# A change to a kernel

A Trainium2 kernel in Tile for eight cores. Each change is traced through the code before it is run; then its result is given, and at the end why.

## The reference

~~~python
import jax, jax.numpy as jnp
from jax import lax
import numpy as np
D_MODEL = 1024
BATCH = 1
SEQ = 1024
DEPTH = 1
CHUNK = 64
CONV_WIDTH = D_MODEL
CONV_GROUPS = 16
CONV_K = 3
LRU_WIDTH = D_MODEL
LRU_HEADS = 16
LRU_HEAD_DIM = LRU_WIDTH // LRU_HEADS
LRU_CONV_K = 4
LRU_C = 8.0
D_FF = ((-(-8 * D_MODEL // 3)) + 255) // 256 * 256
RMS_EPS = 1e-6
IN_WIDTHS = (CONV_WIDTH, CONV_WIDTH, CONV_WIDTH, LRU_WIDTH, LRU_WIDTH, D_MODEL, D_MODEL)
IN_TOTAL = sum(IN_WIDTHS)
SPLIT_POINTS = tuple(int(v) for v in np.cumsum(IN_WIDTHS)[:-1])
kernel_name = "hybrid_shortconv_rglru_gated_merge"
def rmsnorm(x, g):
    xf = x.astype(jnp.float32)
    var = jnp.mean(xf * xf, axis=-1, keepdims=True)
    return (xf * lax.rsqrt(var + RMS_EPS) * g.astype(jnp.float32)).astype(x.dtype)
def causal_depthwise_conv(x, w, b=None):
    K = w.shape[0]
    S = x.shape[1]
    xp = jnp.pad(x, ((0, 0), (K - 1, 0), (0, 0)))
    y = xp[:, 0:S] * w[0]
    for k in range(1, K):
        y = y + xp[:, k:k + S] * w[k]
    if b is not None:
        y = y + b
    return y
def rg_lru(x, w_a, b_a, w_x, b_x, lam):
    Bsz, S, W = x.shape
    f32 = jnp.float32
    xf = x.astype(f32)
    xh = xf.reshape(Bsz, S, LRU_HEADS, LRU_HEAD_DIM)
    r = jax.nn.sigmoid(jnp.einsum('bshd,hde->bshe', xh, w_a.astype(f32)).reshape(Bsz, S, W) + b_a.astype(f32))
    i = jax.nn.sigmoid(jnp.einsum('bshd,hde->bshe', xh, w_x.astype(f32)).reshape(Bsz, S, W) + b_x.astype(f32))
    log_a = -LRU_C * r * jax.nn.softplus(-lam.astype(f32))
    a = jnp.exp(log_a)
    b = jnp.sqrt(-jnp.expm1(2.0 * log_a)) * (i * xf)
    n_chunks = S // CHUNK
    a_c = a.reshape(Bsz, n_chunks, CHUNK, W)
    b_c = b.reshape(Bsz, n_chunks, CHUNK, W)
    def combine(left, right):
        a_l, b_l = left
        a_r, b_r = right
        return a_l * a_r, a_r * b_l + b_r
    a_cum, h_loc = lax.associative_scan(combine, (a_c, b_c), axis=2)
    def step(h_prev, inp):
        a_cum_k, h_loc_k = inp
        h = h_loc_k + a_cum_k * h_prev[:, None, :]
        return h[:, -1], h
    h0 = jnp.zeros((Bsz, W), f32)
    _, hs = lax.scan(step, h0, (jnp.moveaxis(a_cum, 1, 0), jnp.moveaxis(h_loc, 1, 0)))
    return jnp.moveaxis(hs, 0, 1).reshape(Bsz, S, W).astype(x.dtype)
def setup_float32(seed: int = 0) -> dict:
    key = jax.random.key(0)
    ks = jax.random.split(key, 24)
    f32 = jnp.float32
    nrm = lambda k, shape, fan_in: jax.random.normal(k, shape, f32) * (fan_in ** -0.5)
    x = jax.random.normal(ks[0], (BATCH, SEQ, D_MODEL), f32)
    ln1_g = 1.0 + 0.02 * jax.random.normal(ks[1], (DEPTH, D_MODEL), f32)
    w_in = nrm(ks[2], (DEPTH, D_MODEL, IN_TOTAL), D_MODEL)
    conv_a_w = nrm(ks[3], (DEPTH, CONV_K, CONV_WIDTH), CONV_K)
    conv_b_w = nrm(ks[4], (DEPTH, LRU_CONV_K, LRU_WIDTH), LRU_CONV_K)
    conv_b_b = 0.02 * jax.random.normal(ks[5], (DEPTH, LRU_WIDTH), f32)
    lru_wa = nrm(ks[6], (DEPTH, LRU_HEADS, LRU_HEAD_DIM, LRU_HEAD_DIM), LRU_HEAD_DIM)
    lru_ba = 0.02 * jax.random.normal(ks[7], (DEPTH, LRU_WIDTH), f32)
    lru_wx = nrm(ks[8], (DEPTH, LRU_HEADS, LRU_HEAD_DIM, LRU_HEAD_DIM), LRU_HEAD_DIM)
    lru_bx = 0.02 * jax.random.normal(ks[9], (DEPTH, LRU_WIDTH), f32)
    u = jax.random.uniform(ks[10], (DEPTH, LRU_WIDTH), f32, 0.9, 0.999)
    s = u ** (1.0 / LRU_C)
    lru_lambda = jnp.log(s) - jnp.log1p(-s)
    w_out_a = nrm(ks[11], (DEPTH, CONV_WIDTH, D_MODEL), CONV_WIDTH)
    w_out_b = nrm(ks[12], (DEPTH, LRU_WIDTH, D_MODEL), LRU_WIDTH)
    gate_bias = 0.02 * jax.random.normal(ks[13], (DEPTH, 2, D_MODEL), f32)
    w_o = nrm(ks[14], (DEPTH, D_MODEL, D_MODEL), D_MODEL)
    ln2_g = 1.0 + 0.02 * jax.random.normal(ks[15], (DEPTH, D_MODEL), f32)
    w_ffn_gate = nrm(ks[16], (DEPTH, D_MODEL, D_FF), D_MODEL)
    w_ffn_up = nrm(ks[17], (DEPTH, D_MODEL, D_FF), D_MODEL)
    w_ffn_down = nrm(ks[18], (DEPTH, D_FF, D_MODEL), D_FF)
    final_g = 1.0 + 0.02 * jax.random.normal(ks[19], (D_MODEL,), f32)
    return {"x": x, "ln1_g": ln1_g, "w_in": w_in, "conv_a_w": conv_a_w,
            "conv_b_w": conv_b_w, "conv_b_b": conv_b_b, "lru_wa": lru_wa,
            "lru_ba": lru_ba, "lru_wx": lru_wx, "lru_bx": lru_bx,
            "lru_lambda": lru_lambda, "w_out_a": w_out_a, "w_out_b": w_out_b,
            "gate_bias": gate_bias, "w_o": w_o, "ln2_g": ln2_g,
            "w_ffn_gate": w_ffn_gate, "w_ffn_up": w_ffn_up,
            "w_ffn_down": w_ffn_down, "final_g": final_g}
def reference_float32(x, ln1_g, w_in, conv_a_w, conv_b_w, conv_b_b, lru_wa, lru_ba,
              lru_wx, lru_bx, lru_lambda, w_out_a, w_out_b, gate_bias, w_o,
              ln2_g, w_ffn_gate, w_ffn_up, w_ffn_down, final_g):
    for l in range(DEPTH):
        h = rmsnorm(x, ln1_g[l])
        proj = h @ w_in[l]
        b_a, c_a, x_a, x_b, g_b, gate_a_logit, gate_b_logit = jnp.split(proj, SPLIT_POINTS, axis=-1)
        y_a = b_a * causal_depthwise_conv(c_a * x_a, conv_a_w[l])
        u_b = causal_depthwise_conv(x_b, conv_b_w[l], conv_b_b[l])
        y_b = rg_lru(u_b, lru_wa[l], lru_ba[l], lru_wx[l], lru_bx[l], lru_lambda[l])
        y_b = y_b * jax.nn.gelu(g_b)
        merged = (jax.nn.sigmoid(gate_a_logit + gate_bias[l, 0]) * (y_a @ w_out_a[l])
                  + jax.nn.sigmoid(gate_b_logit + gate_bias[l, 1]) * (y_b @ w_out_b[l]))
        x = x + merged @ w_o[l]
        h = rmsnorm(x, ln2_g[l])
        x = x + (jax.nn.silu(h @ w_ffn_gate[l]) * (h @ w_ffn_up[l])) @ w_ffn_down[l]
    return rmsnorm(x, final_g)
_drawn_inputs = setup_float32
def setup_float32(seed=0):
    import zlib
    import numpy as np
    out = dict(_drawn_inputs(seed))
    spreads = {}
    factors = {'ln1_g': 2.743,
     'lru_ba': 59.662,
     'lru_bx': 54.703,
     'gate_bias': 8.0,
     'ln2_g': 12.072,
     'final_g': 8.047,
     'conv_b_b': 4.791}
    for name, (base, spread) in spreads.items():
        noise = np.random.default_rng([zlib.crc32(name.encode()), seed]).standard_normal(out[name].shape)
        drawn = base * np.exp(spread * noise) if base else spread * noise
        out[name] = __import__('jax').numpy.asarray(drawn.astype(out[name].dtype))
    for name, factor in factors.items():
        out[name] = (out[name] * factor).astype(out[name].dtype)
    return out
def setup_inputs():
    return {k: jnp.asarray(v).astype(jnp.bfloat16) for k, v in setup_float32(0).items()}
def reference(**inputs):
    out = reference_float32(**{k: v.astype(jnp.float32) for k, v in inputs.items()})
    return jax.tree.map(lambda v: v.astype(jnp.bfloat16), out)
~~~

## The kernel

This version passes the check below.

~~~python
from concourse import bass, mybir
from concourse.libnrt import (
    PhysicalAddress,
    get_dma_mask_from_physical,
    logical_to_physical_core_id,
)
from concourse.kernels.custom_comms.operand import DstId, remote_transfer
from concourse.masks import make_identity
BF = mybir.dt.bfloat16
F32 = mybir.dt.float32
ACTF = mybir.ActivationFunctionType
ALU = mybir.AluOpType
D = 1024
S = 1024
P = 128
KB = 8
DFF2 = 1408
JB = 11
EPS = 1e-6
MESH = ("core_b", "hbm")
def input_shard_spec():
    return {
        "x": (None, "core_a", None),
        "conv_a_w": (None, None, MESH),
        "conv_b_w": (None, None, MESH),
        "conv_b_b": (None, MESH),
        "lru_wa": (None, MESH, None, None),
        "lru_ba": (None, MESH),
        "lru_wx": (None, MESH, None, None),
        "lru_bx": (None, MESH),
        "lru_lambda": (None, MESH),
        "gate_bias": (None, None, MESH),
        "w_ffn_gate": (None, None, "hbm"),
        "w_ffn_up": (None, None, "hbm"),
        "w_ffn_down": (None, "hbm", None),
    }
def _phys(arm, r):
    base = arm.logical - arm.logical % 8
    return logical_to_physical_core_id(base + r, arm.node_id_4, trn_type="TRN2")
def _split(mask, n, taken=0):
    free = [e for e in range(16) if (mask & ~taken) >> e & 1][:n]
    assert len(free) == n
    return sum(1 << e for e in free)
def kernel(tc, ins, outs):
    nc = tc.nc
    out = outs[0]
    V, A, G, T, SY = nc.vector, nc.scalar, nc.gpsimd, nc.tensor, nc.sync
    x = ins["x"][0]
    w_in = ins["w_in"][0]
    E = mybir.EngineType
    from contextlib import ExitStack
    with ExitStack() as es:
        pp = es.enter_context(tc.sbuf_pool(name="persist", bufs=1))
        ps = es.enter_context(tc.psum_pool(name="ps", bufs=8))
        def bank(dtype=F32, shape=None):
            return ps.tile(shape or [P, 512], dtype, tag="bank", name="bank")
        rxb = pp.tile([P, 2, 4], BF, name="rxb")
        rta = pp.tile([P, 2, 4], BF, name="rta")
        rhl = pp.tile([P, 2], F32, name="rhl")
        txb = pp.tile([P, 2, 4], BF, name="txb")
        tta = pp.tile([P, 2, 4], BF, name="tta")
        thl = pp.tile([P, 2], F32, name="thl")
        rya = pp.tile([P, 8, P], BF, name="rya")
        ryb = pp.tile([P, 8, 2, P], BF, name="ryb")
        rg = pp.tile([P, 8, P], BF, name="rg")
        rh = pp.tile([P, 640], F32, name="rh")
        rp = pp.tile([P, D], BF, name="rp")
        fin = pp.tile([P, 8, D], BF, name="fin")
        yas = pp.tile([P, 4, 2, P], BF, name="yas")
        ybs = pp.tile([P, 4, 2, 2, P], BF, name="ybs")
        gsend = pp.tile([P, 4, 2, P], BF, name="gsend")
        hsend = pp.tile([P, 640], F32, name="hsend")
        g2h = pp.tile([P, 8], F32, name="g2h")
        ident = pp.tile([P, P], BF, name="ident")
        ones = pp.tile([P, P], BF, name="ones")
        prow = pp.tile([64, P], BF, name="prow")
        prow1 = pp.tile([8, P], BF, name="prow1")
        ln1c = pp.tile([P, 8], BF, name="ln1c")
        par = pp.tile([P, 64], F32, name="par")
        mhalf = pp.tile([P, 4], F32, name="mhalf")
        xo = pp.tile([P, D], BF, name="xo")
        woa = pp.tile([P, KB, D], BF, name="woa")
        wob = pp.tile([P, KB, D], BF, name="wob")
        wo = pp.tile([P, KB, D], BF, name="wo")
        wg = pp.tile([P, KB, DFF2], BF, name="wg")
        cc = es.enter_context(
            tc.collective(
                replica_groups=[list(range(8))],
                shared_outs=[rxb[:], rta[:], rhl[:], rya[:], ryb[:], rg[:], rh[:], rp[:], fin[:]],
                sems=16,
            )
        )
        sya, syb, sg, sh, spp = cc.sems[:5]
        sfin = cc.sems[5:13]
        sxb, sta, shl = cc.sems[13:16]
        es.enter_context(
            tc.manual_schedule(engines={E.PE, E.Activation, E.DVE, E.Pool, E.SP})
        )
        p1 = es.enter_context(ExitStack())
        q = p1.enter_context(tc.sbuf_pool(name="ph1", bufs=1))
        q2 = p1.enter_context(tc.sbuf_pool(name="ph1b", bufs=2))
        qx = p1.enter_context(tc.sbuf_pool(name="phx", bufs=4))
        V.memset(prow[:], 0.0)
        make_identity(nc, ident[:])
        V.memset(ones[:], 1.0)
        wz = q.tile([P, 512], BF, name="wz")
        V.memset(wz[:], 0.0)
        V.memset(mhalf[:], -0.5)
        wst = q.tile([P, 2, 2, P], BF, name="wst")
        V.memset(wst[:], 0.0)
        xbp = q.tile([P, 2, 516], BF, name="xbp")
        tap = q.tile([P, 2, 516], BF, name="tap")
        for t in (xbp, tap):
            V.memset(t[:, :, 0:4], 0.0)
        cst = q.tile([P, 8, 2], F32, name="cst")
        dmy = q.tile([P, 8], F32, name="dmy")
        flag = q.tile([P, 1], F32, name="flag")
        V.memset(dmy[:], 1.0)
        at = {}
        xt = {}
        TS = (3, 0, 1, 2)
        for n, t in enumerate(TS):
            xt[t] = qx.tile([P, D], BF, name="xr", tag="xr")
            SY.dma_start(out=xt[t][:], in_=x[t * P : (t + 1) * P, :])
            if n == 0:
                SY.dma_start(out=prow1[:], in_=ins["ln1_g"][0].rearrange("(k c) -> k c", c=P))
        win = [q.tile([P, KB, 2 * P], BF, name=f"win{g}") for g in (3, 1, 2, 0, 4, 5, 6)]
        w4 = w_in.rearrange("(k p) c -> p k c", p=P)
        XB, CA, XA, BA, GB, GTA, GTB = 3, 1, 2, 0, 4, 5, 6
        win = [win[(XB, CA, XA, BA, GB, GTA, GTB).index(g)] for g in range(7)]
        pid = nc.partition_id(engines=[E.SP, E.Activation])
        big = [
            A.dma_start(
                out=win[XB][:, k : k + 4], in_=w4[:, k : k + 4, bass.ds(pid % 4 * (2 * P) + XB * D, 2 * P)]
            )
            for k in (0, 4)
        ]
        grp = pid % 4
        def params(items, eng=G):
            for nm, ap, n in items:
                r0 = at.setdefault("n", 0)
                eng.dma_start(out=prow[r0 : r0 + n, :], in_=ap.rearrange("i (b c) -> (i b) c", c=P))
                at[nm] = r0
                at["n"] = r0 + n
        params(
            (
                ("gb", ins["conv_b_w"][0], 8),
                ("bb", ins["conv_b_b"][:, :], 2),
                ("ga", ins["conv_a_w"][0], 6),
                ("lam", ins["lru_lambda"][:, :], 2),
                ("ba", ins["lru_ba"][:, :], 2),
                ("bx", ins["lru_bx"][:, :], 2),
            ),
        )
        def pcol(nm, b, i=0):
            j = at[nm] + 2 * i + b
            return par[:, j : j + 1]
        xT = q.tile([P, 4, KB, P], BF, name="xT")
        xw = q.tile([P, 4, KB, P], BF, name="xw")
        def load(o, i, depth=4):
            d = SY.dma_start(out=o, in_=i)
            if len(big) >= depth:
                tc.add_manual_dep(
                    d.ins,
                    big[-depth].ins.name,
                    mybir.DependencyInfo(mybir.DependencyClass.Sync, mybir.DependencyReason.DATA),
                    reason="keep the rings short",
                )
            big.append(d)
        def load_w(g):
            for k in range(0, KB, 4):
                load(win[g][:, k : k + 4], w4[:, k : k + 4, bass.ds(grp * (2 * P) + g * D, 2 * P)])
        def chunks(w, nm, step):
            src = ins[nm][0].rearrange("(k p) c -> p k c", p=P)
            n = src.shape[1]
            for k in range(0, n, step):
                e = min(n, k + step)
                load(w[:, k:e], src[:, k:e])
        def cols(w, nm, j, depth):
            src = ins[nm][0].rearrange("(k p) c -> p k c", p=P)
            c = slice(j * P, min(j + 4, JB) * P)
            for k in range(0, KB, 2):
                load(w[:, k : k + 2, c], src[:, k : k + 2, c], depth)
        load_w(CA)
        load_w(XA)
        for i, nm in enumerate(("lru_wa", "lru_wx")):
            wv = ins[nm][0].rearrange("(b h) k c -> h k b c", h=2)
            for h in range(2):
                c = slice(h * 64, h * 64 + 64)
                SY.dma_start(out=wst[c, i, :, c], in_=wv[h])
        params((("gbias", ins["gate_bias"][0], 4), ("ln2", ins["ln2_g"][:, :], 8)), SY)
        for g in (BA, GB, GTA, GTB):
            load_w(g)
        SY.dma_start(out=xo[:], in_=x[bass.ds(grp * P, P), :])
        chunks(woa, "w_out_a", 1)
        chunks(wob, "w_out_b", 1)
        chunks(wo, "w_o", 1)
        cols(wg, "w_ffn_gate", 0, 2)
        ss = q.tile([P, 8], F32, name="ss")
        rs = q.tile([P, 8], F32, name="rs")
        xwv = xw[:].rearrange("p t k r -> p (t k r)").bitcast(F32).rearrange("p (a b c) -> p a b c", a=2, b=2)
        hseq, cpr = xwv[:, 0], xwv[:, 1]
        hin = q.tile([P, 2], F32, name="hin")
        warm = bank()
        for _ in range(4):
            T.matmul(warm[:], ones[:], wz[:], start=True, stop=True)
        pt = bank(BF, [P, 8])
        T.transpose(pt[:], prow1[:], ident[:8, :8])
        V.tensor_copy(ln1c[:], pt[:])
        def pair(src, dst, sem, bit=1):
            for arm in tc.SwitchCoreId([E.Pool], n=512):
                me = arm.logical % 8
                pa = PhysicalAddress.from_phys(_phys(arm, me ^ bit))
                cc.remote_dma_fused(
                    [
                        remote_transfer(
                            dst_ids=[DstId(rid=pa.rid, pnc=pa.pnc)],
                            dma_engine_mask=0xFFFF if bit == 1 else _split(
                                get_dma_mask_from_physical(arm.pa.phys, _phys(arm, me ^ bit)), 8
                            ),
                            remote_sem=sem.sem,
                            src=src,
                            dst=dst,
                        )
                    ]
                )
        def sumsq(t):
            junk = q.tile([P, D], BF, name="junk", tag="junk")
            A.activation(junk[:], xt[t][:], ACTF.Square, accum_out=ss[:, t : t + 1])
        rhi = q.tile([P, 4], BF, name="rhi")
        rlo = q.tile([P, 4], BF, name="rlo")
        rsb = q.tile([P, 512], F32, name="rsb")
        rsb2 = q.tile([P, 512], F32, name="rsb2")
        def root_ss(c):
            G.tensor_scalar(rs[:, c], ss[:, c], 1.0 / D, EPS, ALU.mult, ALU.add)
            G.tensor_tensor(rs[:, c], rs[:, c], mhalf[:, c], ALU.pow)
            G.tensor_copy(rhi[:, c], rs[:, c])
            G.tensor_tensor(rlo[:, c], rs[:, c], rhi[:, c], ALU.subtract)
        def spread(b, ts):
            for t in ts:
                for i, r in enumerate((rhi, rlo)):
                    T.matmul(
                        b[:, t * P : (t + 1) * P],
                        r[:, t : t + 1].to_broadcast([P, P]),
                        ident[:],
                        start=(i == 0),
                        stop=(i == 1),
                    )
        def scaled(eng, t):
            eng.tensor_tensor(
                xT[:, t], xw[:, t], rsb[:, t * P : (t + 1) * P].unsqueeze(1).to_broadcast([P, KB, P]), ALU.mult
            )
        def trans(src, k0):
            pz = bank(BF, [P, 4, P])
            for k in range(4):
                T.transpose(pz[:, k], src[:, (k0 + k) * P : (k0 + k + 1) * P], ident[:])
            return pz
        def evac(t, pz, k0):
            V.tensor_tensor(
                xw[:, t, k0 : k0 + 4], pz[:], ln1c[:, k0 : k0 + 4].unsqueeze(2).to_broadcast([P, 4, P]), ALU.mult
            )
        def proj_c(g, i, b, c, src=None, ks=range(KB)):
            bv = b[:].rearrange("p (c r) -> p c r", r=P)
            for k in ks:
                T.matmul(
                    bv[:, c],
                    win[g][:, k, i * P : i * P + P],
                    (src or xT)[:, c, k, :],
                    start=(k == 0),
                    stop=(k == KB - 1),
                )
        def proj(g, i, src=None):
            b = bank()
            proj_c(g, i, b, slice(0, 4), src)
            return b
        st = [{}, {}]
        r4 = lambda ap: ap.rearrange("p (d r) -> p d r", r=P)
        def halo(t, r):
            V.tensor_scalar(t[:, :, 0:4], r[:], flag[:, 0:1], None, ALU.mult)
        def conv_b(h, c):
            if c.stop == 512:
                st[h]["u"] = q2.tile([P, 512], F32, name="u", tag="u")
                st[h]["ub"] = q2.tile([P, 512], BF, name="ub")
            u, ub = st[h]["u"], st[h]["ub"]
            for k in range(4):
                src = xbp[:, h, 1 + k + c.start : 1 + k + c.stop]
                if k == 0:
                    V.tensor_scalar(u[:, c], src, pcol("gb", h), pcol("bb", h), ALU.mult, ALU.add)
                else:
                    V.scalar_tensor_tensor(
                        (ub if k == 3 else u)[:, c], src, pcol("gb", h, k), u[:, c], ALU.mult, ALU.add
                    )
        def c_a(h):
            st[h]["cab"] = proj(CA, h, xw)
        def c_a2(h):
            ca = st[h]["ca"] = q2.tile([P, 512], F32, name="ca", tag="ca")
            V.tensor_tensor(ca[:], st[h]["cab"][:], rsb2[:], ALU.mult)
        def x_a(h):
            st[h]["xa"] = proj(XA, h, xw)
        def x_a2(h):
            V.tensor_tensor(tap[:, h, 4:516], st[h]["xa"][:], st[h]["ca"][:], ALU.mult)
        def gates_mm(h):
            z = st[h]["z"] = [bank(), bank()]
            for i in range(2):
                T.matmul(z[i][:], wst[:, i, h], st[h]["ub"][:], start=True, stop=True)
        def lru_act(h):
            zr, zi = st[h]["z"]
            tr = q2.tile([P, 512], F32, name="tr", tag="u")
            ti = q2.tile([P, 512], BF, name="ti")
            av = st[h]["av"] = qx.tile([P, 512], F32, name="av", tag="xr")
            tv = st[h]["tv"] = q2.tile([P, 512], BF, name="tv")
            c = lambda i: cst[:, i, h : h + 1]
            A.activation(tr[:], zr[:], ACTF.Tanh, bias=c(3), scale=0.5)
            A.activation(ti[:], zi[:], ACTF.Tanh, bias=c(4), scale=0.5)
            A.activation(tv[:], tr[:], ACTF.Tanh, bias=c(2), scale=c(2))
            A.activation(av[:], tr[:], ACTF.Exp, bias=c(1), scale=c(1))
            A.activation(tr[:], av[:], ACTF.Square)
            st[h]["sq"], st[h]["ti"] = tr, ti
        def lru_iu(h):
            ti = st[h]["ti"]
            iu = st[h]["iu"] = q2.tile([P, 512], BF, name="iu")
            G.tensor_scalar(ti[:], ti[:], 1.0, None, ALU.add)
            G.tensor_tensor(iu[:], ti[:], st[h]["ub"][:], ALU.mult)
        def lru_tv(h):
            V.scalar_tensor_tensor(st[h]["tv"][:], st[h]["sq"][:], 1.0, st[h]["tv"][:], ALU.add, ALU.mult)
        def root(h):
            A.activation(st[h]["tv"][:], st[h]["tv"][:], ACTF.Sqrt, scale=0.25)
        def conv_a(h):
            cv = q2.tile([P, 512], F32, name="cv", tag="ca")
            cvb = st[h]["cvb"] = q2.tile([P, 512], BF, name="cvb")
            src = lambda k: tap[:, h, 2 + k : 514 + k]
            V.tensor_scalar(cv[:], src(0), pcol("ga", h, 0), None, ALU.mult)
            V.scalar_tensor_tensor(cv[:], src(1), pcol("ga", h, 1), cv[:], ALU.mult, ALU.add)
            V.scalar_tensor_tensor(cvb[:], src(2), pcol("ga", h, 2), cv[:], ALU.mult, ALU.add)
        def b_a(h):
            st[h]["ba"] = proj(BA, h)
        def y_a(h):
            V.tensor_tensor(yas[:, :, h], r4(st[h]["cvb"][:]), r4(st[h]["ba"][:]), ALU.mult)
        def g_b(h):
            st[h]["gb"] = proj(GB, h)
        def gelu(h):
            glb = st[h]["glb"] = q2.tile([P, 512], BF, name="glb")
            A.activation(glb[:], st[h]["gb"][:], ACTF.Gelu_apprx_tanh)
        def lru_in(h):
            V.tensor_tensor(st[h]["iu"][:], st[h]["iu"][:], st[h]["tv"][:], ALU.mult)
        def scan(h):
            V.tensor_tensor_scan(hseq[:, h], st[h]["av"][:], st[h]["iu"][:], 0.0, ALU.mult, ALU.add)
        def cumprod(h):
            V.tensor_tensor_scan(cpr[:, h], st[h]["av"][:], wz[:], 1.0, ALU.mult, ALU.add)
        def y_b(h):
            V.scalar_tensor_tensor(cpr[:, h], cpr[:, h], hin[:, h : h + 1], hseq[:, h], ALU.mult, ALU.add)
            V.tensor_tensor(ybs[:, :, h, 0], r4(cpr[:, h]), r4(st[h]["glb"][:]), ALU.mult)
        def gate(i, h):
            b = proj((GTA, GTB)[i], h)
            A.activation(gsend[:, :, h] if i else ybs[:, :, h, 1], r4(b[:]), ACTF.Tanh, bias=cst[:, 5 + i, h : h + 1], scale=0.5)
        def a2a(src, dst, sem):
            for arm in tc.SwitchCoreId([E.Pool], n=512):
                me = arm.logical % 8
                ph = arm.pa.phys
                dests = range(me // 4 * 4, me // 4 * 4 + 4)
                masks = {d: get_dma_mask_from_physical(ph, _phys(arm, d)) for d in dests}
                trs, taken = [], 0
                for d in sorted(dests, key=lambda d: (bin(masks[d]).count("1"), d)):
                    em = _split(masks[d], 4, taken)
                    taken |= em
                    pa = PhysicalAddress.from_phys(_phys(arm, d))
                    trs.append(
                        remote_transfer(
                            dst_ids=[DstId(rid=pa.rid, pnc=pa.pnc)],
                            dma_engine_mask=em,
                            remote_sem=sem.sem,
                            src=src(d % 4),
                            dst=dst(slice(me % 4 * 2, me % 4 * 2 + 2)),
                        )
                    )
                cc.remote_dma_fused(trs)
        full = slice(0, 512)
        f = lambda ap: ap[:].rearrange("p b r -> p (b r)")
        def tile_in(t):
            pz = [trans(xt[t], k0) for k0 in (0, 4)]
            for i in range(2):
                evac(t, pz[i], 4 * i)
            sumsq(t)
        for arm in tc.SwitchCoreId([E.Pool], n=512):
            G.memset(flag[:], float(arm.logical % 8 // 4))
        rsp = bank()
        xb = [bank(), bank()]
        def xb_mm(t, ks):
            for i in range(2):
                proj_c(XB, i, xb[i], slice(t, t + 1), xw, ks)
        def rs_of(ts):
            c = slice(ts[0] * P, (ts[-1] + 1) * P)
            spread(rsp, ts)
            A.activation(rsb[:, c], rsp[:, c], ACTF.Copy)
        tile_in(3)
        tile_in(0)
        root_ss(slice(3, 4))
        lo, hi = range(4), range(4, KB)
        xb_mm(3, lo)
        xb_mm(3, hi)
        xb_mm(0, lo)
        tile_in(1)
        xb_mm(0, hi)
        tile_in(2)
        rs_of([3])
        root_ss(slice(0, 3))
        xb_mm(1, lo)
        xb_mm(1, hi)
        for i in range(2):
            V.tensor_tensor(txb[:, i], xb[i][:, 508:512], rsb[:, 508:512], ALU.mult)
        pair(f(txb), f(rxb), sxb, 4)
        cc.wait_inc(sxb, 8, acquire=[rxb[:]])
        ca0 = st[0]["cab"] = bank()
        proj_c(CA, 0, ca0, slice(3, 4), xw)
        xb_mm(2, range(KB))
        spread(rsp, [0, 1, 2])
        pt = bank(BF, [P, 64])
        T.transpose(pt[:], prow[:], ident[:64, :64])
        V.tensor_copy(par[:], pt[:])
        A.activation(rsb[:, :384], rsp[:, :384], ACTF.Copy)
        A.activation(rsb2[:], rsp[:], ACTF.Square)
        proj_c(CA, 0, ca0, slice(0, 2), xw)
        proj_c(CA, 0, ca0, slice(2, 3), xw)
        for t in range(4):
            scaled(G, t)
        for i in range(2):
            V.tensor_tensor(xbp[:, i, 4:516], xb[i][:], rsb[:], ALU.mult)
        halo(xbp, rxb)
        A.activation(cst[:, 0, :], par[:, at["lam"] : at["lam"] + 2], ACTF.Softplus, scale=-1.0)
        A.activation(dmy[:], dmy[:], ACTF.Tanh)
        conv_b(0, full)
        c_a2(0)
        V.tensor_scalar(cst[:, 3], par[:, at["ba"] : at["ba"] + 2], 0.5, None, ALU.mult)
        V.tensor_scalar(cst[:, 4], par[:, at["bx"] : at["bx"] + 2], 0.5, None, ALU.mult)
        V.tensor_scalar(cst[:, 1], cst[:, 0], -4.0, None, ALU.mult)
        V.tensor_scalar(cst[:, 2], cst[:, 0], 4.0, None, ALU.mult)
        c_a(1)
        x_a(0)
        gates_mm(0)
        lru_act(0)
        lru_iu(0)
        conv_b(1, full)
        x_a(1)
        gates_mm(1)
        c_a2(1)
        x_a2(0)
        x_a2(1)
        V.tensor_copy(tta[:], tap[:, :, 512:516])
        pair(f(tta), f(rta), sta, 4)
        cc.wait_inc(sta, 8, acquire=[rta[:]])
        lru_act(1)
        lru_iu(1)
        b_a(0)
        lru_tv(0)
        cumprod(0)
        b_a(1)
        halo(tap, rta)
        conv_a(0)
        V.tensor_scalar(
            cst[:, 5:7],
            par[:, at["gbias"] : at["gbias"] + 4].rearrange("p (i b) -> p i b", b=2),
            0.5,
            None,
            ALU.mult,
        )
        V.tensor_copy(g2h[:], par[:, at["ln2"] : at["ln2"] + 8])
        lru_tv(1)
        root(0)
        root(1)
        cumprod(1)
        lru_in(0)
        scan(0)
        lru_in(1)
        scan(1)
        V.tensor_copy(thl[:], hseq[:, :, 511])
        pair(thl[:], rhl[:], shl, 4)
        cc.wait_inc(shl, 8, acquire=[rhl[:]])
        conv_a(1)
        y_a(0)
        y_a(1)
        a2a(lambda d: f(yas[:, d]), lambda m: f(rya[:, m]), sya)
        g_b(0)
        gelu(0)
        g_b(1)
        gelu(1)
        V.tensor_scalar(hin[:], rhl[:], flag[:, 0:1], None, ALU.mult)
        y_b(0)
        y_b(1)
        gate(0, 0)
        gate(0, 1)
        f3 = lambda ap: ap.rearrange("p b i r -> p (b i r)")
        a2a(lambda d: f3(ybs[:, d]), lambda m: f3(ryb[:, m]), syb)
        gate(1, 0)
        gate(1, 1)
        cc.wait_inc(sya, 16, acquire=[rya[:]])
        cc.wait_inc(syb, 16, acquire=[ryb[:]])
        a2a(lambda d: f(gsend[:, d]), lambda m: f(rg[:, m]), sg)
        cc.wait_inc(sg, 16, acquire=[rg[:]])
        p1.close()
        z = es.enter_context(tc.sbuf_pool(name="ph2", bufs=1, reuse_waits="tile"))
        z2 = es.enter_context(tc.sbuf_pool(name="ph2b", bufs=2, reuse_waits="tile"))
        wu = z.tile([P, KB, DFF2], BF, name="wu")
        wd = z.tile([P, JB, D], BF, name="wd")
        gf = z.tile([P, D], BF, name="gf")
        cols(wu, "w_ffn_up", 0, 3)
        for j in (4, 8):
            cols(wg, "w_ffn_gate", j, 3 if j == 4 else 4)
            cols(wu, "w_ffn_up", j, 4)
        chunks(wd, "w_ffn_down", 1)
        SY.dma_start(out=gf[:], in_=ins["final_g"][:].partition_broadcast(P))
        mg = z.tile([P, KB, P], BF, name="mg")
        pab = {}
        def out_proj(i, mh):
            b = pab[i, mh] = bank()
            w, y = ((woa, rya[:]), (wob, ryb[:, :, 0]))[i]
            for m in range(4):
                mm = mh * 4 + m
                for k in range(KB):
                    T.matmul(
                        b[:, m * P : (m + 1) * P],
                        w[:, k, mm * P : (mm + 1) * P],
                        y[:, k],
                        start=(k == 0),
                        stop=(k == KB - 1),
                    )
        def merge(mh):
            ms = slice(mh * 4, mh * 4 + 4)
            t1 = z2.tile([P, 4, P], BF, name="t1")
            t2 = z2.tile([P, 4, P], BF, name="t2")
            for i, tt in enumerate((t1, t2)):
                V.scalar_tensor_tensor(
                    tt[:],
                    rg[:, ms] if i else ryb[:, ms, 1],
                    1.0,
                    pab[i, mh][:].rearrange("p (m r) -> p m r", r=P),
                    ALU.add,
                    ALU.mult,
                )
            V.tensor_tensor(mg[:, ms], t1[:], t2[:], ALU.add)
        out_proj(0, 0)
        out_proj(0, 1)
        out_proj(1, 0)
        merge(0)
        out_proj(1, 1)
        merge(1)
        x1 = z.tile([P, D], BF, name="x1")
        hs_v = hsend[:, :512].bitcast(BF).rearrange("p (k r) -> p k r", r=P)
        rs_own = hsend[:, 512:640]
        jk = z.tile([P, D], BF, name="jk")
        s2 = z.tile([P, 8], F32, name="s2")
        s2b = z.tile([P, 2], BF, name="s2b")
        wb = [bank(), bank()]
        tb = [bank(BF, [P, 2, P]) for _ in range(4)]
        bv = bank()
        def w_o_mm(n, ks):
            for k in ks:
                T.matmul(
                    wb[n][:], mg[:, k], wo[:, k, n * 512 : n * 512 + 512], start=(k == 0), stop=(k == KB - 1)
                )
        def x1_add(n, i):
            c = slice(i * 256, i * 256 + 256)
            o = slice(n * 512 + i * 256, n * 512 + i * 256 + 256)
            V.scalar_tensor_tensor(x1[:, o], wb[n][:, c], 0.5, xo[:, o], ALU.mult, ALU.add)
        def x1_tr(n, i):
            for m in (2 * i, 2 * i + 1):
                mm = n * 4 + m
                T.transpose(tb[n * 2 + i][:, m - 2 * i], x1[:, mm * P : (mm + 1) * P], ident[:])
        def x1_out(n, i):
            ms = slice(n * 4 + 2 * i, n * 4 + 2 * i + 2)
            g2 = g2h[:, ms].unsqueeze(2).to_broadcast([P, 2, P])
            V.tensor_tensor(hs_v[:, ms], tb[n * 2 + i][:], g2, ALU.mult)
        def x1_sq(n):
            ns = slice(n * 512, n * 512 + 512)
            A.activation(jk[:, ns], x1[:, ns], ACTF.Square, accum_out=s2[:, n : n + 1])
        w_o_mm(0, range(4))
        w_o_mm(1, range(4))
        w_o_mm(0, range(4, 8))
        x1_add(0, 0)
        x1_add(0, 1)
        x1_sq(0)
        w_o_mm(1, (4, 5))
        x1_tr(0, 0)
        x1_out(0, 0)
        w_o_mm(1, (6,))
        x1_tr(0, 1)
        w_o_mm(1, (7,))
        x1_out(0, 1)
        x1_add(1, 0)
        x1_add(1, 1)
        x1_sq(1)
        dmy2 = z.tile([P, 4], F32, name="dmy2")
        def second_half():
            for i in range(2):
                x1_tr(1, i)
            for i in range(2):
                x1_out(1, i)
        def ffn_rstd():
            for i in range(2):
                T.matmul(
                    bv[:, :P], s2b[:, i : i + 1].to_broadcast([P, P]), ident[:], start=(i == 0), stop=(i == 1)
                )
            V.tensor_copy(rs_own, bv[:, :P])
            pair(hsend[:], rh[:], sh)
            cc.wait_inc(sh, 16, acquire=[rh[:]])
        G.tensor_tensor(s2[:, 2:3], s2[:, 0:1], s2[:, 1:2], ALU.add)
        G.tensor_scalar(s2[:, 2:3], s2[:, 2:3], 1.0 / D, EPS, ALU.mult, ALU.add)
        G.tensor_tensor(s2[:, 3:4], s2[:, 2:3], mhalf[:, :1], ALU.pow)
        G.tensor_copy(s2b[:, 0:1], s2[:, 3:4])
        G.tensor_tensor(s2b[:, 1:2], s2[:, 3:4], s2b[:, 0:1], ALU.subtract)
        def gate_up(hT, nm):
            hv = hT[:, :512].bitcast(BF).rearrange("p (k r) -> p k r", r=P)
            rsv = hT[:, 512:640]
            hid = z.tile([P, JB, P], BF, name=f"hid{nm}")
            for j0 in range(0, JB, 4):
                n = min(4, JB - j0)
                bg, bu = bank(), bank()
                def part(b, w, ks, first=False):
                    for j in range(n):
                        for k in ks:
                            T.matmul(
                                b[:, j * P : (j + 1) * P],
                                w[:, k, (j0 + j) * P : (j0 + j + 1) * P],
                                hv[:, k],
                                start=(j == 0 and k == 0) if first else (k == 0),
                                stop=(k == KB - 1),
                                skip_group_check=first,
                            )
                if j0 == 0 and nm == "own":
                    part(bg, wg, (0, 1), True)
                    part(bg, wg, (2, 3), True)
                    part(bu, wu, (0, 1), True)
                    second_half()
                    part(bu, wu, (2, 3), True)
                    part(bg, wg, (4, 5), True)
                    part(bg, wg, (6, 7), True)
                    ffn_rstd()
                    part(bu, wu, range(4, 8), True)
                else:
                    part(bg, wg, range(KB))
                    part(bu, wu, range(KB))
                rb = rsv.unsqueeze(1).to_broadcast([P, n, P])
                gg = z2.tile([P, 4, P], F32, name="gg")
                gs = z2.tile([P, 4, P], BF, name="gs")
                uu = z2.tile([P, 4, P], BF, name="uu")
                v3 = lambda b: b[:, : n * P].rearrange("p (j r) -> p j r", r=P)
                V.tensor_tensor(gg[:, :n], v3(bg), rb, ALU.mult)
                A.activation(gs[:, :n], gg[:, :n], ACTF.Silu)
                V.tensor_tensor(uu[:, :n], v3(bu), rb, ALU.mult)
                V.tensor_tensor(hid[:, j0 : j0 + n], gs[:, :n], uu[:, :n], ALU.mult)
            return hid
        def down(hid, n, b, last):
            for k in range(JB):
                T.matmul(
                    b[:], hid[:, k], wd[:, k, n * 512 : n * 512 + 512], start=(k == 0), stop=(k == JB - 1 and not last)
                )
        hid_own = gate_up(hsend, "own")
        hid_peer = gate_up(rh, "peer")
        A.activation(dmy2[:], mhalf[:], ACTF.Sqrt, scale=-1.0)
        psend = z.tile([P, D], BF, name="psend")
        bs = [bank(), bank()]
        down(hid_peer, 0, bs[0], False)
        V.tensor_copy(psend[:, :512], bs[0][:])
        down(hid_peer, 1, bs[1], False)
        V.tensor_copy(psend[:, 512:], bs[1][:])
        pair(psend[:], rp[:], spp)
        cc.wait_inc(spp, 16, acquire=[rp[:]])
        cuts = (0, 512, 832, 1024)
        fs = z.tile([P, 8], F32, name="fs")
        xg = z.tile([P, 832], F32, name="xg")
        xs = z.tile([P, 832], BF, name="xs")
        rpx = z.tile([P, 192], BF, name="rpx")
        fsend = z.tile([P, D], BF, name="fsend")
        G.tensor_tensor(xg[:, :512], rp[:, :512], x1[:, :512], ALU.add)
        G.tensor_tensor(xg[:, 512:], rp[:, 512:832], x1[:, 512:832], ALU.add)
        V.tensor_tensor(rpx[:], rp[:, 832:], x1[:, 832:], ALU.add)
        for n in range(3):
            c0, c1 = cuts[n], cuts[n + 1]
            ns = slice(c0, c1)
            b = bank()
            bv_ = b[:, : c1 - c0]
            for k in range(JB):
                T.matmul(bv_, hid_own[:, k], wd[:, k, ns], start=(k == 0), stop=(n < 2 and k == JB - 1))
            if n < 2:
                V.tensor_tensor(xg[:, ns], bv_, xg[:, ns], ALU.add)
                A.activation(jk[:, ns], xg[:, ns], ACTF.Square, scale=D**-0.5, accum_out=fs[:, n : n + 1])
            else:
                T.matmul(bv_, ident[:], rpx[:], start=False, stop=True)
                A.activation(jk[:, ns], bv_, ACTF.Square, scale=D**-0.5, accum_out=fs[:, n : n + 1])
            if n < 2:
                V.tensor_tensor(xs[:, ns], xg[:, ns], gf[:, ns], ALU.mult)
            if n == 1:
                V.scalar_tensor_tensor(fs[:, 5:6], fs[:, 1:2], EPS, fs[:, 0:1], ALU.add, ALU.add)
        A.activation(fs[:, 3:4], fs[:, 2:3], ACTF.Sqrt, bias=fs[:, 5:6])
        V.reciprocal(fs[:, 3:4], fs[:, 3:4])
        V.scalar_tensor_tensor(fsend[:, 832:], bv_, fs[:, 3:4], gf[:, 832:], ALU.mult, ALU.mult)
        A.activation(fsend[:, 512:832], xs[:, 512:], ACTF.Copy, scale=fs[:, 3:4])
        V.tensor_scalar(fsend[:, :512], xs[:, :512], fs[:, 3:4], None, ALU.mult)
        ov = out[0].rearrange("(r p) c -> p r c", p=P)
        for arm in tc.SwitchCoreId([E.Pool], n=512):
            me = arm.logical % 8
            p0 = _phys(arm, 0)
            m = get_dma_mask_from_physical(arm.pa.phys, p0)
            if m == 0xFFFF:
                m = 0xFFFF if me < 2 else 0x00FF
            pa = PhysicalAddress.from_phys(p0)
            if me == 0:
                for r in range(1, 8):
                    cc.wait_inc(sfin[r], 16 if r == 1 else 8, acquire=[fin[:, r]])
                continue
            cc.remote_dma_fused(
                [
                    remote_transfer(
                        dst_ids=[DstId(rid=pa.rid, pnc=pa.pnc)],
                        dma_engine_mask=m,
                        remote_sem=sfin[me].sem,
                        src=fsend[:],
                        dst=fin[:, me],
                    )
                ]
            )
        with tc.If(pid == 0):
            SY.dma_start(out=ov[:, 0], in_=fsend[:])
            for r in (1, 2, 4, 6):
                SY.dma_start(out=ov[:, r], in_=fin[:, r])
            for r in (5, 3, 7):
                A.dma_start(out=ov[:, r], in_=fin[:, r])
~~~

## The check

Each version is built for the chip and then run in the instruction-level simulator with its race detector on. The run must end, and the outputs must be finite and agree with the reference within bounds. A version can fail by a data race, a semaphore race, a deadlock, NaN or inf, wrong values, a read of memory that it has not written, or a refusal by the build. The simulator fills memory that was never written with NaN and refuses most reads of bytes that still belong to an earlier tile. Tile gives a tile its slot at its first write; tiles of one tag take their slots in the order in which the code first writes them, while other ready work may be reordered; a deadlock over slots is found when the kernel is built. The race detector takes semaphore waits and drains, with what follows from them, as order. Queue order serves between TensorE's matmuls and transposes, except in the row-tile case below; on another engine it does not order a compute instruction's write after an earlier compute instruction's read, whatever the distance. It also counts as data races, when nothing orders them, two engines on one PSUM bank and 32-partition quadrant, reads included; two matmuls from different row tiles of one tiling mode into one bank and quadrant; and two Pool instructions in which different Q7 cores both read or both write the same 16 partitions, the cores being counted from each operand's start partition. A wait on an engine's compute instruction covers its earlier compute instructions. Most reads of SBUF or PSUM bytes last written under another tensor's name are refused, padding included.

## Change 1, to the kernel above

~~~diff
--- before.py
+++ after.py
@@ -268,6 +268,7 @@
                     (src or xT)[:, c, k, :],
                     start=(k == 0),
                     stop=(k == KB - 1),
+                    skip_group_check=(len(ks) < KB),
                 )
         def proj(g, i, src=None):
             b = bank()
@@ -397,8 +398,8 @@
         root_ss(slice(3, 4))
         lo, hi = range(4), range(4, KB)
         xb_mm(3, lo)
+        xb_mm(0, lo)
         xb_mm(3, hi)
-        xb_mm(0, lo)
         tile_in(1)
         xb_mm(0, hi)
         tile_in(2)
~~~

### Trace

1. Hunk 1: in `proj_c`, every matmul gets `skip_group_check=(len(ks) < KB)`; operands, shapes and flags `start=(k == 0)` and `stop=(k == KB - 1)` stay. Hunk 2: in the prologue, `xb_mm(0, lo)` moves ahead of `xb_mm(3, hi)`. Touched: the PSUM banks `xb[0]` and `xb[1]`, columns 384:512 (t=3) and 0:128 (t=0), and reads of `xw[:, 3]`, `xw[:, 0]` and `win[XB]`. No tag, semaphore or shape changes.

2. Hunk 1, legality. `ks` is a `range` in every call: `lo` = range(4), `hi` = range(4, 8), `range(KB)`. `len(ks)` is 4, 4 or 8, so the keyword is True only for the lo and hi halves of `xb_mm`, and False in `proj`, the three `ca0` pieces and `xb_mm(2, range(KB))`. The same keyword is passed to `T.matmul` in `part`, so it exists. It alters no start or stop flag; it only silences a check on open groups.

3. Hunk 2, operands. Does `xb_mm(0, lo)` read `xw[:, 0, 0:4]` before it is written? `tile_in(3)` and `tile_in(0)` both stand earlier, and `evac(0, pz[0], 0)` writes k 0..3. The weights for k 0..3 come from the first of the two `big` loads and those for 4..7 from the second, both issued earlier. The move therefore creates no early read. TensorE has no new dependency on anything issued after it, so no cycle appears.

4. Banks. `xb = [bank(), bank()]` are F32 [P, 512], 2048 bytes per partition, one whole bank each. `bv[:, c]` with c = slice(3, 4) is columns 384:512, with slice(0, 1) columns 0:128: different columns, same bank. M is 128 (`win[g][:, k, i * P : i * P + P]`), so all four quadrants are written. Two groups now share every bank and quadrant of `xb[i]`.

5. Run for i = 0, old order: t=3 k 0..3 (start at k=0), t=3 k 4..7 (stop at 7), then t=0 k=0 start. The t=3 sum was finished when the t=0 start came, and a start clears bits, not data, so the sum stayed intact.

6. New order for `xb[0]`:
   - t=3, k=0, start=True: bits of the bank cleared, columns 384:512 overwritten, their bits set.
   - t=3, k=1,2,3: bits set, accumulate. Columns hold the sum over k 0..3.
   - t=0, k=0, start=True: does this clear only columns 0:128? The Trainium skill's PSUM page says the zero region of a first matmul is the whole 2 KiB bank on the quadrants written. So bits of 384:512 go clear while the data stay.
   - t=0, k=1,2,3: accumulate in 0:128.
   - t=3, k=4, start=False: bits of 384:512 are clear, so it overwrites. The sum over k 0..3 is lost.
   - t=3, k=5,6,7: accumulate. The columns end with k 4..7 only.
   `xb[1]` goes the same way at i=1.

7. Is t=0 hurt as well? Between `xb_mm(0, lo)` and `xb_mm(0, hi)` stand only t=3 matmuls with start False and the transposes of `tile_in(1)`, which write other banks from `bank(BF, ...)`. Bits of 0:128 stay set, so t=0 is right. `xb_mm(1, lo)` starts after `xb_mm(0, hi)`, with every group closed; t=1 and t=2 are right.

8. Could the queue be reordered to rescue it? PE is under `tc.manual_schedule`, and matmuls complete in program order, so the sequence of step 6 is fixed. No other engine touches `xb` before `txb` is formed, so no race or collision arises.

9. Consequence. `V.tensor_tensor(txb[:, i], xb[i][:, 508:512], ...)` sends damaged halo values, and `V.tensor_tensor(xbp[:, i, 4:516], xb[i][:], rsb[:], ...)` takes 128 of 512 rows with half of the 1024-long contraction missing. `conv_b`, both LRU gates and `scan` use it, then `thl` carries the final state to the peer. The values remain finite: Tanh and Exp see moderate inputs, and all bytes were written. The error is as large as the branch's own signal on a quarter of the rows, far above bf16 noise.

10. Weighing: the check on open groups that might have objected is skipped for these calls, no memory is unwritten and no order is missing. The fault of step 6 is certain on every schedule and visible only in the numbers. The forecast is finite, wrong output.

Verdict before the run: it gives wrong values (chance of passing: 3 in 100).

### Result

The version gave wrong values.

~~~text
AssertionError: relative error 8.365740e-02 > 2e-2
assert 0.08365740359885251 < 0.02
~~~

## Trying a fix

Step 6 found this fault: the lost k 0..3 sum in columns 384:512 gives the relative error 8.365740e-02 against the bound 2e-2. The t=0 group must open without clearing the bank's bits; the t=3 start already cleared them, so the new order can stay.

~~~diff
--- before.py
+++ after.py
@@ -260,5 +260,5 @@
                 xw[:, t, k0 : k0 + 4], pz[:], ln1c[:, k0 : k0 + 4].unsqueeze(2).to_broadcast([P, 4, P]), ALU.mult
             )
-        def proj_c(g, i, b, c, src=None, ks=range(KB)):
+        def proj_c(g, i, b, c, src=None, ks=range(KB), first=True):
             bv = b[:].rearrange("p (c r) -> p c r", r=P)
             for k in ks:
@@ -267,5 +267,5 @@
                     win[g][:, k, i * P : i * P + P],
                     (src or xT)[:, c, k, :],
-                    start=(k == 0),
+                    start=(first and k == 0),
                     stop=(k == KB - 1),
                     skip_group_check=(len(ks) < KB),
@@ -387,7 +387,7 @@
         rsp = bank()
         xb = [bank(), bank()]
-        def xb_mm(t, ks):
+        def xb_mm(t, ks, first=True):
             for i in range(2):
-                proj_c(XB, i, xb[i], slice(t, t + 1), xw, ks)
+                proj_c(XB, i, xb[i], slice(t, t + 1), xw, ks, first)
         def rs_of(ts):
             c = slice(ts[0] * P, (ts[-1] + 1) * P)
@@ -399,5 +399,5 @@
         lo, hi = range(4), range(4, KB)
         xb_mm(3, lo)
-        xb_mm(0, lo)
+        xb_mm(0, lo, False)
         xb_mm(3, hi)
         tile_in(1)
~~~

In each xb bank only t=3, k=0 starts while two groups are open. Columns 0:128 have clear bits, so t=0, k=0 overwrites them, and 384:512 keep theirs for k 4..7. The starts of t=1 and t=2 come after both sums are complete. The risk is a group opened without a start in a fresh bank; part already opens groups this way under the same keyword. Space, semaphores and order are unchanged, so a pass is likely. Chance of passing: 95 in 100.

The patched version passed the check.

The pass confirms that withholding the t=0 start, and nothing else, is enough: both halves of the change stay, `xb_mm(0, lo)` still precedes `xb_mm(3, hi)`, and no order is added. In the patched order no start falls while two groups are open: the t=3, k=0 start comes before the t=0 group opens, so the forecast's first sentence after the diff is loose there. The patch cures the fault; it was not run on a chip. It gives up nothing of the change. The printed lines show no other place to mend. Whether the kept `skip_group_check` is needed was not tested alone.

## Why change 1 failed

The deciding rule is the Trainium skill's PSUM page: a matmul with the first flag clears the written bits of the whole 2 KiB bank on the quadrants it writes, while the data stay. Before the change, `xb_mm(3, hi)` stood before `xb_mm(0, lo)`, so the t=3 group was complete when its bits were cleared. A chip would be harmed: the page describes the same lost partial sum without an error.

The trace in hindsight. The forecast was right. Step 6 decided it, by following the bits of columns 384:512 through the t=0 start to the overwrite at k=4. Step 2's reading that the keyword only silences a check rests on its name, since the builder's code is not printed; the finite wrong result agrees with it, and so does the patched version, which passes with the keyword kept. Step 9's measure, an error as large as the branch's own signal on a quarter of the rows, is an estimate that the single figure in the message does not measure. The message does not name the tile, so the location rests on the code and on the pass of the patched version, which alters the start flag of the t=0 group alone.

To carry over. When matmul groups that share a PSUM bank and quadrant are interleaved, check that no group's start falls between another group's first and last matmul, even at disjoint columns, and most carefully where `skip_group_check` is added in the same change.
